# A change to a kernel

A Trainium2 kernel in raw Bass. Each change is traced through the code before it is run; then its result is given, and at the end why.

## The inputs

From the reference program:

~~~python
D_MODEL = 1024
BATCH = 1
SEQ = 256
DEPTH = 2
GRID_W = 64
CTX_LEN = 256
N_MIXERS = 3
NORM_EPS = 1e-6
CHUNK = 64
GLA_HEADS = 4
GLA_KEY = D_MODEL // 2
GLA_VAL = D_MODEL
GLA_DK = GLA_KEY // GLA_HEADS
GLA_DV = GLA_VAL // GLA_HEADS
GLA_RANK = 16
GLA_GATE_NORM = 16.0
GLA_IN = 2 * GLA_KEY + 2 * GLA_VAL + 2 * GLA_RANK
RW_HEAD = 64
RW_HEADS = D_MODEL // RW_HEAD
RW_DECAY_LORA = 64
RW_A_LORA = 64
RW_G_LORA = 160
RW_GN_EPS = 64e-5
MB_INNER = 2 * D_MODEL
MB_HEADDIM = 64
MB_HEADS = MB_INNER // MB_HEADDIM
MB_GROUPS = 4
MB_HPG = MB_HEADS // MB_GROUPS
MB_STATE = 128
MB_BC = MB_GROUPS * MB_STATE
MB_CONV_W = 5
MB_CONV_CH = MB_INNER + 2 * MB_BC
MB_IN = 2 * MB_INNER + 2 * MB_BC + 2 * MB_HEADS
D_FF = 2816
N_EXPERTS = 8
TOP_K = 2
D_FF_EXPERT = 3584
N_GLA = len(range(0, DEPTH, N_MIXERS))
N_RWKV = len(range(1, DEPTH, N_MIXERS))
N_MAMBA = len(range(2, DEPTH, N_MIXERS))
N_DENSE = len(range(0, DEPTH, 2))
N_MOE = len(range(1, DEPTH, 2))
~~~

The reference program's inputs, by name, type and shape:

~~~text
x: float32 [1, 256, 1024]
c: float32 [1, 1024]
ctx: float32 [1, 256, 1024]
c_ctx: float32 [1024]
mod_w: float32 [2, 1024, 6144]
mod_b: float32 [2, 6144]
norm_g: float32 [2, 4, 1024]
gla_w_in: float32 [1, 1024, 3104]
gla_w_g2: float32 [1, 2, 16, 512]
gla_b_g: float32 [1, 2, 512]
gla_norm_g: float32 [1, 256]
gla_w_out: float32 [1, 1024, 1024]
rw_mu: float32 [1, 6, 1024]
rw_w_rkv: float32 [1, 3, 1024, 1024]
rw_w_o: float32 [1, 1024, 1024]
rw_w0: float32 [1, 2, 1024]
rw_w1: float32 [1, 2, 1024, 64]
rw_w2: float32 [1, 2, 64, 1024]
rw_a0: float32 [1, 2, 1024]
rw_a1: float32 [1, 2, 1024, 64]
rw_a2: float32 [1, 2, 64, 1024]
rw_g1: float32 [1, 1024, 160]
rw_g2: float32 [1, 160, 1024]
rw_k_k: float32 [1, 1024]
rw_k_a: float32 [1, 1024]
rw_r_k: float32 [1, 16, 64]
rw_ln_g: float32 [1, 1024]
rw_ln_b: float32 [1, 1024]
mb_w_in: float32 [0, 1024, 5184]
mb_conv_w: float32 [0, 5, 3072]
mb_conv_b: float32 [0, 3072]
mb_dt_bias: float32 [0, 2, 32]
mb_a_log: float32 [0, 2, 32]
mb_d: float32 [0, 32]
mb_norm_g: float32 [0, 2048]
mb_w_out: float32 [0, 2048, 1024]
ff_w_gu: float32 [1, 1024, 5632]
ff_w_d: float32 [1, 2816, 1024]
moe_router: float32 [1, 1024, 8]
moe_w_gu: float32 [1, 8, 1024, 7168]
moe_w_d: float32 [1, 8, 3584, 1024]
~~~

## The kernel

This version passes the check below. Parts that the changes do not touch are left out, as marked.

~~~python
import concourse.bass as bass
from concourse import mybir
from contextlib import ExitStack
import numpy as np
F32 = mybir.dt.float32
ALU = mybir.AluOpType
ACT = mybir.ActivationFunctionType
AX = mybir.AxisListType
P = 128
D = 1024
KT = D // P
SEG = 256
TOK = 2 * SEG
CH = 64
NCH = TOK // CH
EPS = 1e-6
GH, GDK, GDV, GRANK = 4, 128, 256, 16
# ... lines 18 to 20 left out
RING = 6
SLOT = 2048
PACKS = [[("mod_b", 96), ("c", 8), ("c_ctx", 8), ("gla_b_g", 8), ("gla_norm_g", 2)],
         [("norm_g", 64), ("rw_mu", 48), ("rw_w0", 16)],
         [("rw_a0", 16), ("rw_k_k", 8), ("rw_k_a", 8), ("rw_r_k", 8), ("rw_ln_g", 8), ("rw_ln_b", 8)]]
VEC = {}
# ... lines 27 to 29 left out
        VEC[_name] = _n * P + _row
        _row += _rows
HP = D // P
SC = SEG // CH
GW = 64
GRK = 160
DECAY = float(np.exp(-0.5))
N_MASKS = 2 * (5 + 6 * 2 * 2)
NE, FE = 8, 3584
# ... lines 39 to 41 left out
GCOLS = 896
# ... lines 43 to 47 left out
def hybrid_backbone(nc, A, out):
    ctx = ExitStack()
    with ctx:
        def sb(name, cols):
            return ctx.enter_context(nc.sbuf_tensor(name, [P, cols], F32))
        def sem(name):
            return ctx.enter_context(nc.semaphore(name))
        X = sb("x_stream", KT * TOK)[:, :].rearrange("p (k t) -> p k t", k=KT)
        ARENA = 32000
        ring_arena = sb("ring_arena", RING * SLOT + ARENA)
        ring, arena = ring_arena[:, 0:RING * SLOT], ring_arena[:, RING * SLOT:]
        vecs = sb("vecs", 3 * P)
# ... lines 60 to 67 left out
        sq = sb("sq", 2 * TOK)
        std = sb("std", TOK)
        rstd = sb("rstd", TOK)
        ntmp = sb("ntmp", 2 * TOK)
        banks = ctx.enter_context(nc.psum_tensor("banks", [P, 8 * 512], F32))
        ps = [banks[:, 512 * i:512 * i + 512] for i in range(8)]
        def at(off, *dims):
            n = 1
            for d in dims:
                n *= d
            assert off + n <= ARENA, (off, n)
            v = arena[:, off:off + n]
            if len(dims) == 2:
                return v.rearrange("p (a b) -> p a b", a=dims[0])
            if len(dims) == 3:
                return v.rearrange("p (a b c) -> p a b c", a=dims[0], b=dims[1])
            return v
# ... lines 85 to 89 left out
        K = at(6144, GH, TOK)
        V = at(8192, 4, GVAL)
        O1 = at(8192, KT, TOK)
        R = at(12288, KT, TOK)
# ... lines 94 to 103 left out
        ST = at(20480, 2, GDV)
        KC = at(29248, GH, TOK)
        QD, KI = [QF, Q], [KF, K]
        csil = [at(31744, KT, 32), at(22528, KT, 32)]
        mod_rows = [ntmp[:, 512 * (r % 2):512 * (r % 2) + 512] if r < 3 else at(21504 + 512 * (r % 2), 512) for r in range(6)]
        H2 = at(0, KT, TOK)
        HID = at(4096, FT, TOK)
        SIL = at(15360, 4, TOK)
        O2 = at(17408, KT, TOK)
        KK, KEY = at(0, SC, HP, CH), at(2048, SC, HP, CH)
        AA = [at(4096 + 2048 * d, SC, HP, CH) for d in range(2)]
# ... lines 115 to 122 stand in the diff
        LW1, LA1, LG1 = at(25088, KT, P), at(26112, KT, P), at(27136, KT, GRK)
        LW2, LA2 = at(28416, D), at(29440, D)
        G1 = at(30464, SEG)
        G2 = masks2[0:GRK - P, 0:SEG]
        LM = [[at(30720 + 64 * (2 * m + q), CH) for q in range(2)] for m in range(6)]
        STRICT = [at(30720 + 64 * (12 + q), CH) for q in range(2)]
# ... lines 129 to 144 stand in the diff
            WORK[d]["e2"] = WORK[d]["sum"]
            WORK[d]["e3"] = X[:, :, CH * (2 + d):CH * (2 + d) + CH]
            WORK[d]["ST"] = X[:, :, CH * d:CH * d + CH]
        U1 = at(4096, SC, HP, CH)
        GW2A, GW2B = at(18432, D), at(19456, D)
        O3 = at(20480, KT, SEG)
# ... lines 151 to 174 left out
        S = {n: sem(n) for n in (
# ... lines 176 to 194 left out
        def second_items(eng, item):
            eng.wait_ge(S["route"], 1)
            with eng.Fori(0, MORE_ITEMS) as x:
                over = eng.value_load(more_i[0:1, bass.ds(x, 1)], min_val=0, max_val=1)
                n = eng.value_load(more_i[0:1, bass.ds(x + MORE_ITEMS, 1)], min_val=NE, max_val=NE + MORE_ITEMS)
                with eng.If(over > 0):
                    item(x, n)
# ... lines 202 to 207 stand in the diff
            return slice(SEG * sg, SEG * sg + SEG)
# ... lines 209 to 214 stand in the diff
        gu_in = [sem(f"gu_in{i}") for i in range(GU_RING)]
        wd_in = [sem(f"wd_in{i}") for i in range(WD_RING)]
        N_SMALL = 2
        def cols256(w, n, width=256):
            v = w.rearrange("(k p) n -> p k n", p=P)
            return [v[:, :, i * 256:i * 256 + width] for i in range(n)]
        chunks, frees, first = [], [], {}
        def stream(name, views, said, start, step):
            first[name] = len(chunks)
            for i, v in enumerate(views):
                chunks.append(v)
                frees.append((S[said], start + step * (i + 1)))
# ... lines 227 to 241 left out
        ffa, ffb = cols256(A["ff_w_gu"][0][:, 0:DFF], 11), cols256(A["ff_w_gu"][0][:, DFF:2 * DFF], 11)
# ... lines 243 to 245 left out
        stream("ff_d", [A["ff_w_d"][0].rearrange("(k p) n -> p k n", p=P)[:, 2 * i:2 * i + 2, :] for i in range(11)], "ffd", 0, 1)
        stream("mod5", mod_rounds(1, 2), "mod_mm", 40, 1)
        rkv = A["rw_w_rkv"][0]
        PJ1 = [49, 49 + 50]
        PROJ_END = [49 + 50, 49 + 50 + 60]
        KEY_PJ = [p + 34 for p in PJ1]
        MIX_DONE = [PJ1[sg] + n for sg, ns in enumerate(((1, 18, 42, 50), (1, 18, 42, 50, 58, 60))) for n in ns]
        for sg in range(2):
            for n, name in ((1, "k"), (2, "v"), (0, "r"))[:2 + sg]:
# ... lines 255 to 270 stand in the diff
            def value(self, lat, i, name):
                n = len(self.steps[lat])
# ... lines 273 to 279 stand in the diff
            return v.rearrange("p (k n) -> p k n", k=k)
        def arrived(eng, cid):
            eng.wait_ge(w_in[cid % RING], 16 * (cid // RING + 1))
        block = ctx.enter_context(nc.Block())
        @block.sync
        def _(sp):
            for n, name in enumerate(("ctx", "x")):
                sp.dma_start(x_tm[:, 2 * n:2 * n + 2, :],
                             A[name][0].rearrange("(t p) d -> p t d", p=P)).then_inc(S["x_in"], 16)
            for n, pack in enumerate(PACKS):
                row = 0
                for name, rows in pack:
                    v = A[name]
# ... lines 293 to 296 left out
                    sp.dma_start(packs[row:row + rows, n, :], v.rearrange("(r c) -> r c", c=P)).then_inc(S["vec_in"], 16)
                    row += rows
            for cid, src in enumerate(chunks):
                if cid >= RING:
                    sp.wait_ge(*frees[cid - RING])
                for lat, name in enumerate(("rw_k1", "rw_o")):
                    if cid == first[name]:
                        for d in range(2):
                            sp.wait_ge(dv_s[d], DVS.before(lat, SC))
                kk, cc = src.shape[1], src.shape[2]
                dst = ring[:, (cid % RING) * SLOT:(cid % RING) * SLOT + kk * cc].rearrange("p (k n) -> p k n", k=kk)
                sp.dma_start(dst, src).then_inc(w_in[cid % RING], 16)
                if cid == RING - 1:
# ... lines 310 to 312 left out
                    for d in range(2):
                        sp.dma_start(W2[16 * d:16 * d + 16, d, :], A["gla_w_g2"][0, d]).then_inc(S["small_in"], 16)
            gu, wd = A["moe_w_gu"][0], A["moe_w_d"][0]
            def expert(e, n):
                for g in range(GROUPS):
                    for half in range(2):
                        col = half * FE + GCOLS * g
                        for kp in range(4):
                            u = 8 * g + 4 * half + kp
                            src = gu[e, 256 * kp:256 * kp + 256, col:col + GCOLS].rearrange("(k p) n -> p k n", p=P)
                            sp.wait_ge(S["gu_used"], GU_UNITS * n + u + 1)
                            sp.dma_start(gu_slots[u % GU_RING].rearrange("p (k n) -> p k n", k=2), src).then_inc(gu_in[u % GU_RING], 16)
                for u in range(WD_UNITS):
                    src = wd[e, SEG * u:SEG * u + SEG, :].rearrange("(k p) n -> p k n", p=P)
# ... lines 327 to 338 left out
        def _(pool):
            g = nc.gpsimd
            n = [0]
            def link(ins):
                n[0] += 1
                ins.then_inc(S["p_chain"], 1)
                pool.wait_ge(S["p_chain"], n[0])
# ... lines 346 to 367 left out
            for q in range(2):
                rows = slice(CH * q, CH * q + CH)
                def select(v, op, base, mult, pattern):
                    g.affine_select(out=v[rows], in_=v[rows], compare_op=op, fill=0.0, base=base,
                                    pattern=pattern, channel_multiplier=mult).then_inc(S["masks1"], 1)
                    count[0] += 1
# ... lines 374 to 380 stand in the diff
                    link(g.memset(HEAD_ONES[CH:P, CH:P], 1.0))
                select(STRICT[0], ALU.is_gt, 0, -1, [[1, CH]])
                select(STRICT[1], ALU.is_gt, 0, 1, [[-1, CH]])
                select(INCL[0], ALU.is_ge, 0, -1, [[1, CH]])
                select(INCL[1], ALU.is_ge, 0, 1, [[-1, CH]])
                select(EYE2, ALU.is_equal, 0, 1, [[-1, CH]])
                for m in range(6):
                    h, b, nb = 2 ** m, 2 ** (m + 1), CH // 2 ** (m + 1)
                    for w in range(2):
                        cols = LM[m][w].rearrange("p (n z) -> p n z", z=b)
                        link(g.memset(cols[rows, :, (0 if w == 0 else h):(h if w == 0 else b)], 0.0))
# ... lines 392 to 395 left out
            for sg in range(2):
                if sg == 1:
                    for d in range(2):
                        pool.wait_ge(pe_s[d], PES.before(0, SC))
                        pool.wait_ge(dv_s[d], DVS.before(0, SC))
                for dst, src in ([(LW1[:, :, CH * d:CH * d + CH], A["rw_w1"][0, d].rearrange("(k p) n -> p k n", p=P)) for d in range(2)]
# ... lines 402 to 405 left out
                    pool.dma_start(dst, src).then_inc(S["rw_small"], 16)
            for d in range(2):
                pool.wait_ge(pe_s[d], all_scanned)
                pool.wait_ge(dv_s[d], DVS.before(1, SC))
            pool.dma_start(GW2A[:, :], A["rw_g2"][0, 0:P, :]).then_inc(S["rw_small"], 16)
            pool.dma_start(GW2B[0:GRK - P, :], A["rw_g2"][0, P:GRK, :]).then_inc(S["rw_small"], 16)
            pool.wait_ge(S["post_done"], 3 * KT)
            pool.dma_start(RT[:, :, :], A["moe_router"][0].rearrange("(k p) n -> p k n", p=P)).then_inc(S["rt_in"], 16)
# ... lines 414 to 427 left out
        def _(pe):
# ... lines 429 to 436 left out
            for n, pack in enumerate(PACKS):
                rows = sum(r for _, r in pack)
# ... lines 439 to 453 left out
            def mod_select(r, bank):
                pe.wait_ge(S["mod_copy"], r + 1)
                pick = ident[:, :].rearrange("p (j b) -> p j b", b=32)[:, :, 0:2]
# ... lines 457 to 533 left out
            pe.wait_ge(S["pj_out"], tile[0])
# ... lines 535 to 623 left out
            def mix(sg):
                pe.wait_ge(S["mix_ready"], jn[0] + 1)
# ... lines 626 to 632 left out
            def segment(sg):
                norm_stats(4 + sg, SEG)
                pe.wait_ge(S["rw_small"], 16 * 7 * (sg + 1))
                for w1, w2, hid in ((LW1, LW2, WL), (LA1, LA2, AL)):
                    hidden(w1, P, mix(sg))
                    pe.wait_ge(S["pj_out"], tile[0])
# ... lines 639 to 642 left out
                project(first[f"rw_k{sg}"], mix(sg), SEG, 4)
                for p in range(HP):
# ... lines 645 to 647 left out
                    T.matmul(ps[6 + p % 2][:, 0:SEG], HEAD_ONES[:, :], sq[:, (p % 2) * TOK:(p % 2) * TOK + SEG],
                             start=True, stop=True).then_inc(S["kn_mm"], 1)
                project(first[f"rw_v{sg}"], mix(sg), SEG, 4)
                if sg:
                    project(first["rw_r1"], mix(sg), SEG, 4)
                    src = mix(sg)
                    hidden(LG1[:, :, 0:P], P, src)
                    hidden(LG1[:, :, P:GRK], GRK - P, src)
# ... lines 656 to 712 stand in the diff
                    pe.wait_ge(S["st_zero"], 2)
                for i in range(SC):
                    scan(sg, i)
            for d in range(2):
                pe.wait_ge(dv_s[d], DVS.before(1, SC))
            for p in range(HP):
# ... lines 719 to 721 left out
                T.matmul(by_chunk(ps[p % 2]), HEAD_ONES[:, :], U1[:, :, p, :], start=True, stop=True).then_inc(S["b_mm"], 1)
            for p in range(HP):
                if p >= 2:
                    pe.wait_ge(S["mean_sub"], p - 1)
                T.matmul(by_chunk(ps[2 + p % 2]), HEAD_ONES[:, :], YY[:, :, p, :], start=True, stop=True).then_inc(S["mean_mm"], 1)
# ... lines 727 to 749 left out
            pe.wait_ge(S["pj_out"], tile[0])
# ... lines 751 to 785 left out
            def item(n):
# ... lines 787 to 795 left out
                for g in range(GROUPS):
                    for half in range(2):
                        pe.wait_ge(S["sil" if half == 0 else "hh"], 2 * GROUPS * n + 2 * g)
                        for kp in range(4):
# ... lines 800 to 804 left out
                            for c, kk in [(c, kk) for c in range(GT_N) for kk in range(2)]:
                                bank = ps[2 * half + c // 4]
                                for h in range(2):
                                    ins = T.matmul(bank[CH * h:CH * h + CH, (c % 4) * CAP:(c % 4) * CAP + CAP],
                                                   w[:, kk, c * P + CH * h:c * P + CH * h + CH], XG[:, 2 * kp + kk, :],
                                                   start=(kp == 0 and kk == 0 and c % 4 == 0), stop=(kp == 3 and kk == 1),
                                                   skip_group_check=True)
# ... lines 812 to 842 left out
        def _(act):
            C = nc.scalar
            n_link = [0]
            def link(ins):
                n_link[0] += 1
                ins.then_inc(S["s_chain"], 1)
                act.wait_ge(S["s_chain"], n_link[0])
# ... lines 850 to 856 left out
            def modulate(m, dst, layer, sub, segs):
                for k in range(KT):
                    act.wait_ge(S["nt_ready"], KT * m + k + 1)
                    for q, sg in enumerate(segs):
                        ins = C.activation(dst[:, k, q * SEG:(q + 1) * SEG],
                                           ntmp[:, (k % 2) * TOK + q * SEG:(k % 2) * TOK + (q + 1) * SEG], ACT.Identity,
                                           scale=pre_gain(layer, sub, k, sg), bias=mod(layer, 3 * sub, k, sg))
# ... lines 864 to 876 left out
            def empty(dst, func=ACT.Copy, rows=P, width=TOK, **kw):
# ... lines 878 to 880 left out
                src = ps[n % 6][0:rows, 0:width]
                if len(dst.shape) == 3:
                    src = src.rearrange("p (c t) -> p c t", c=SC)
# ... lines 884 to 889 left out
            def prep(d, between):
# ... lines 891 to 893 left out
                for h in range(GH):
                    col = VEC["gla_b_g"] + GH * d + h
                    empty(LA[:, h, :], ACT.Identity, bias=vecs[:, col:col + 1])
                act.wait_ge(S["pj_out"], tile[0])
# ... lines 898 to 934 left out
            act.wait_ge(S["pj_out"], tile[0])
# ... lines 936 to 939 left out
            for p in range(FT // 2):
                for j in range(2):
# ... lines 942 to 945 left out
                    C.activation(SIL[:, n % 4, :], ps[4 * (p % 2) + j][:, :], ACT.Silu).then_inc(S["ff_sil"], 1)
            act.wait_ge(S["ffd"], FT // 2)
            for k in range(KT):
                C.copy(O2[:, k, :], ps[k][:, :]).then_inc(S["ffd_out"], 1)
# ... lines 950 to 953 left out
            def norm_root(sg, p):
                act.wait_ge(S["kn_max"], HP * sg + p + 1)
                q = slice((p % 2) * TOK, (p % 2) * TOK + SEG)
                C.activation(ntmp[:, q], ntmp[:, q], ACT.Sqrt).then_inc(S["kn_sqrt"], 1)
            def segment(sg):
# ... lines 959 to 961 left out
                for hid, func, base, dst in ((WL, ACT.Tanh, "rw_w0", SG), (AL, ACT.Copy, "rw_a0", AA)):
                    empty(hid[:, :], func, width=SEG)
                    for d in range(2):
                        for p in range(HP):
                            col = VEC[base] + HP * d + p
                            empty(pairs(dst[d], p), ACT.Sigmoid, width=SEG, bias=vecs[:, col:col + 1])
                for p in range(HP):
# ... lines 969 to 972 left out
                    col = VEC["rw_k_k"] + p
                    C.activation(sq[:, (p % 2) * TOK:(p % 2) * TOK + SEG], ps[n % 6][:, 0:SEG], ACT.Square,
                                 scale=vecs[:, col:col + 1]).then_inc(S["k_sq"], 1)
                    empty(pairs(KEY, p), width=SEG)
# ... lines 977 to 980 left out
                for p in range(HP):
                    empty(pairs(VT, p), width=SEG)
                if sg:
                    for p in range(HP):
                        empty(pairs(RR, p), width=SEG)
                    empty(G1[:, :], ACT.Sigmoid, width=SEG)
# ... lines 987 to 1028 stand in the diff
                    act.wait_ge(dv_s[d], DVS.before(sg, SC))
            for p in range(HP):
                act.wait_ge(S["mean_sub"], p + 1)
                if p >= 2:
                    act.wait_ge(S["var_mm"], p - 1)
                C.activation(sq[:, (p % 2) * TOK:(p % 2) * TOK + SEG], pairs(YY, p), ACT.Square).then_inc(S["var_sq"], 1)
# ... lines 1035 to 1037 left out
                C.activation(std[:, 0:SEG], ps[4 + p % 2][:, 0:SEG], ACT.Sqrt, scale=1.0 / CH, bias=64e-5).then_inc(S["var_std"], 1)
            for k in range(KT):
                empty(O3[:, k, :], width=SEG)
            act.wait_ge(S["pj_out"], tile[0])
# ... lines 1042 to 1045 left out
            for n in range(4):
                act.wait_ge(S["h_tm"], n + 1)
                C.copy(HTM[:, n // 2, 512 * (n % 2):512 * (n % 2) + 512], ps[n][:, :]).then_inc(S["h_tm_out"], 1)
            act.wait_ge(S["ex_in"], 1)
            C.activation(EXL[:, :, :], EXL[:, :, :], ACT.Exp).then_inc(S["ex_out"], 1)
            def item(n):
                for q in range(2):
                    act.wait_ge(S["xg"], 2 * n + q + 1)
                    C.copy(XG[:, 4 * q:4 * q + 4, :], ps[4 + q][:, 0:4 * CAP].rearrange("p (a b) -> p a b", a=4))                        .then_inc(S["xg_out"], 1)
                for g in range(GROUPS):
                    act.wait_ge(S["gu_used"], GU_RING + GU_UNITS * n + 8 * g + 4)
                    act.wait_ge(S["hh"], 2 * GROUPS * n + 2 * g)
                    C.activation(SX[:, 0:4, :], ps[0][:, 0:4 * CAP].rearrange("p (a b) -> p a b", a=4), ACT.Silu).then_inc(S["sil"], 1)
                    C.activation(SX[:, 4:7, :], ps[1][:, 0:3 * CAP].rearrange("p (a b) -> p a b", a=3), ACT.Silu).then_inc(S["sil"], 1)
                act.wait_ge(S["pwt"], n + 1)
                C.copy(PWT[0:CAP, :], ps[4][0:CAP, 0:SEG]).then_inc(S["pwt_out"], 1)
                act.wait_ge(S["wd_used"], WD_RING + WD_UNITS * (n + 1))
                for h in range(2):
                    C.copy(YS[0:CAP, 512 * h:512 * h + 512], ps[6 + h][0:CAP, :]).then_inc(S["yd_out"], 1)
# ... lines 1065 to 1069 left out
            for n in range(4):
                act.wait_ge(S["out_t"], n + 1)
                C.copy(OT[:, n // 2, 512 * (n % 2):512 * (n % 2) + 512], ps[n][:, :]).then_inc(S["out_c"], 1)
        @block.vector
        def _(dve):
            Vv = nc.vector
            n_link = [0]
            def link(ins):
                n_link[0] += 1
                ins.then_inc(S["v_chain"], 1)
                dve.wait_ge(S["v_chain"], n_link[0])
# ... lines 1081 to 1126 left out
            for n in range(3):
                rows = sum(r for _, r in PACKS[n])
# ... lines 1129 to 1259 left out
            def segment(sg):
                normalise(4 + sg, 2 + sg, X[:, :, tok_cols(sg)], SEG)
                dve.wait_ge(S["h_ready"], KT * (3 + sg))
                shift(sg)
                for j in (1, 4, 2, 3, 0, 5)[:4 + 2 * sg]:
                    n = jn[0]
                    jn[0] += 1
                    if n >= 2:
                        dve.wait_ge(S["pj"], MIX_DONE[n - 2])
                    for k in range(KT):
                        col = VEC["rw_mu"] + KT * j + k
                        ins = Vv.scalar_tensor_tensor(XJ[n % 2][:, k, :], XX[:, k, :], vecs[:, col:col + 1], HS[:, k, :],
                                                      ALU.mult, ALU.add)
# ... lines 1273 to 1278 stand in the diff
                for p in range(HP + 1):
                    if p < HP:
                        q = slice((p % 2) * TOK, (p % 2) * TOK + SEG)
                        dve.wait_ge(S["kn_mm"], HP * sg + p + 1)
                        if p >= 2:
                            dve.wait_ge(S["kn_rcp"], HP * sg + p - 1)
                        Vv.tensor_scalar(ntmp[:, q], ps[6 + p % 2][:, 0:SEG], 1e-24, None, ALU.max).then_inc(S["kn_max"], 1)
                    if p >= 1:
# ... lines 1287 to 1290 left out
                        Vv.reciprocal(rstd[:, 0:SEG], ntmp[:, q]).then_inc(S["kn_rcp"], 1)
                        dve.wait_ge(S["kn_rcp"], HP * sg + o + 1)
                        dve.wait_ge(S["pj_out"], KEY_PJ[sg] + o + 1)
                        col = VEC["rw_k_k"] + o
# ... lines 1295 to 1297 left out
            def pick(v, d, g):
                return v[:, g % SC if d == 0 else SC - 1 - g % SC, :, :]
            def sums(g):
                for d in range(2):
                    w = WORK[d]
                    sg_c = pick(SG[d], d, g).rearrange("p a b -> p (a b)")
                    run = w["sum"].rearrange("p a b -> p (a b)")
                    if d == 1:
                        sg_c, run = sg_c[:, ::-1], run[:, ::-1]
                    Vv.tensor_tensor_scan(run, chunk_reset[:, :], sg_c, 0.0, ALU.mult, ALU.add).then_inc(pre_v[d], 1)
                for d in range(2):
                    w = WORK[d]
                    dve.wait_ge(pre_v[d], 3 * g + 1)
                    Vv.tensor_tensor(w[f"A{g % 2}"], w["sum"], pick(SG[d], d, g), ALU.subtract).then_inc(pre_v[d], 1)
            def removal(g):
                for d in range(2):
                    dve.wait_ge(pre_s[d], 3 * g + 1)
                    e1 = WORK[d][f"A{g % 2}"]
# ... lines 1316 to 1325 stand in the diff
                    for c, n in what:
                        dve.wait_ge(c.sems[d], c.value(lat, i, n))
                    dve.wait_ge(dv_s[d], DVS.before(lat, i) + said[d])
                def said_one(d):
                    said[d] += 1
                said = [0, 0]
                def mult(d, dst, a, b, *what):
                    need(d, *what)
                    Vv.tensor_tensor(dst, a, b, ALU.mult).then_inc(dv_s[d], 1)
                    said_one(d)
                def add(d, dst, a, b, *what):
# ... lines 1337 to 1389 stand in the diff
                if sg == 0:
# ... lines 1391 to 1414 stand in the diff
            for p in range(HP):
                dve.wait_ge(S["b_mm"], p + 1)
                Vv.tensor_tensor(VT[:, :, p, :], VT[:, :, p, :], bank3(p % 2), ALU.mult).then_inc(S["b_out"], 1)
            for p in range(HP):
                dve.wait_ge(S["mean_mm"], p + 1)
                Vv.scalar_tensor_tensor(YY[:, :, p, :], bank3(2 + p % 2), -1.0 / CH, YY[:, :, p, :],
                                        ALU.mult, ALU.add).then_inc(S["mean_sub"], 1)
            for p in range(HP):
                y = YY[:, :, p, :]
                dve.wait_ge(S["var_std"], p + 1)
                link(Vv.reciprocal(rstd[:, 0:SEG], std[:, 0:SEG]))
                Vv.tensor_tensor(y, y, rstd[:, 0:SEG].rearrange("p (c t) -> p c t", c=SC), ALU.mult).then_inc(S["yn"], 1)
# ... lines 1427 to 1515 left out
~~~

## The check

Each version is built for the chip and then run in the instruction-level simulator with its race detector on. The run must end, and the outputs must be finite and agree with the reference within bounds. A version can fail by a data race, a semaphore race, a deadlock, NaN or inf, wrong values, a read of memory that it has not written, or a refusal by the build. The simulator fills memory that was never written with NaN and refuses most reads of bytes that still belong to an earlier tile.

## Change 1, to the kernel above

~~~diff
--- before.py
+++ after.py
@@ -115,8 +115,10 @@
         SG = [at(8192 + 2048 * d, SC, HP, CH) for d in range(2)]
         VT = at(12288, SC, HP, CH)
         RR = at(14336, SC, HP, CH)
-        YY = at(16384, SC, HP, CH)
+        YY = at(22528, SC, HP, CH)
         XX = at(16384, KT, SEG)
+        KD = [at(16384, SC, HP, CH), KEY]
+        KD_TMP = at(18432, SC, HP, CH)
         HS = at(18432, KT, SEG)
         XJ = [at(20480 + 2048 * n, KT, SEG) for n in range(2)]
         WL, AL = at(24576, SEG), at(24832, SEG)
@@ -129,16 +131,14 @@
         INCL = [at(30720 + 64 * (14 + q), CH) for q in range(2)]
         EYE2 = at(30720 + 64 * 16, CH)
         HEAD_ONES = at(31808, P)
-        PC = [at(31936 + 8 * d, HP) for d in range(2)]
-        KAM = at(31952, HP)
+        PC = [[at(31936 + 8 * (2 * q + d), HP) for d in range(2)] for q in range(2)]
+        KAM = at(31968, HP)
         def by_pair(v):
             return v.rearrange("p (a b) -> p a b", a=HP)
-        scan_tiles = [by_pair(arena[:, 18432 + 512 * n:18432 + 512 * n + 512]) for n in range(22)]
+        scan_tiles = [by_pair(arena[:, 18432 + 512 * n:18432 + 512 * n + 512]) for n in range(22) if not 8 <= n < 12]
         scan_tiles += [by_pair(ring[:, 512 * n:512 * n + 512]) for n in range(RING * SLOT // 512)]
-        scan_tiles += [by_pair(v[:, 512 * n:512 * n + 512]) for v in (sq, ntmp) for n in range(2)]
         WORK = []
-        SCAN_NAMES = ("B", "K", "T", "TT", "X", "A0", "A1", "R", "Bt", "Kt", "Vt", "Lak", "Mrb", "Mrk", "W", "SA",
-                      "NT1", "NT2", "NT3", "NT4", "NT5", "t", "kka")
+        SCAN_NAMES = ("B", "K", "T", "TT", "X", "A0", "A1", "R0", "R1", "Bt", "Kt", "Vt", "Lak", "Mrb", "Mrk", "W", "SA", "NT")
         for d in range(2):
             WORK.append(dict(zip(SCAN_NAMES, scan_tiles[d::2])))
             WORK[d]["sum"] = by_pair((std, rstd)[d][:, :])
@@ -202,6 +202,11 @@
             return eng.value_load(more_i[0:1, 2 * MORE_ITEMS:2 * MORE_ITEMS + 1], min_val=NE, max_val=NE + MORE_ITEMS)
         def two_banks(b):
             return banks[:, 512 * b:512 * b + 1024].rearrange("p (a b) -> p a b", a=HP)
+        def scan_bank(d, pair, half):
+            v = banks[:, 512 * (4 * d + 2 * pair):512 * (4 * d + 2 * pair) + 1024]
+            return v.rearrange("p (g s a b) -> p g s a b", g=2, s=2, a=4)[:, :, half]
+        def by_bank(v):
+            return v.rearrange("p (g a) b -> p g a b", g=2)
         def by_chunk(bank):
             return bank[:, 0:SEG].rearrange("p (c t) -> p c t", c=SC)
         def tok_cols(sg):
@@ -209,6 +214,7 @@
         pe_s = [sem(f"scan_pe{d}") for d in range(2)]
         dv_s = [sem(f"scan_dve{d}") for d in range(2)]
         ac_s = [sem(f"scan_act{d}") for d in range(2)]
+        fr_s = [sem(f"scan_front{d}") for d in range(2)]
         pre_v = [sem(f"pre_dve{d}") for d in range(2)]
         pre_s = [sem(f"pre_act{d}") for d in range(2)]
         w_in = [sem(f"w_in{i}") for i in range(RING)]
@@ -255,16 +261,15 @@
                 stream(f"rw_{name}{sg}", cols256(rkv[n], 4), "pj", PJ1[sg] + 34 + 8 * "kvr".index(name), 2)
         stream("rw_o", cols256(A["rw_w_o"][0], 4), "pj", PROJ_END[1], 2)
         levels = range(1, 6)
-        PE_STEPS, DV_STEPS, AC_STEPS = [], [], []
+        PE_STEPS, DV_STEPS, AC_STEPS, FR_STEPS = [], [], [], []
         for lat in range(2):
-            PE_STEPS.append(["Vt", "NT", "Lak"] + ["Mrb", "Mrk"] * lat + ["Bt", "Kt", "T0"]
-                            + [x for l in levels for x in [f"X{l}"] + [f"TX{l}"] * (l < 5) + [f"TXT{l}"]]
-                            + ["W", "SA"] + ["y"] * lat + ["U"])
-            DV_STEPS.append(["kka", "B"] + ["R"] * lat + ["PC", "t1", "t2", "t3", "K", "TT0", "TT", "NT1", "Lak"]
-                            + ["Mrb", "Mrk"] * lat
-                            + ["NT2", "NT3", "NT4", "NT5"] + [x for l in levels for x in [f"T{l}"] * (l < 5) + [f"TT{l}"]]
-                            + ["y"] * lat + ["U", "ST"])
-            AC_STEPS.append(["Vt", "Bt", "Kt", "T0"] + [f"X{l}" for l in levels] + ["W", "SA"])
+            PE_STEPS.append(["NT", "Vt", "N", "Lak"] + ["Mrb", "Mrk"] * lat + ["Bt", "TT0", "X1", "TX1", "Kt"]
+                            + [x for l in range(1, 4) for x in (f"TT{l}", f"X{l + 1}", f"TX{l + 1}")]
+                            + ["TT4", "X5", "TXT5", "W high", "W", "SA"] + ["y high", "y"] * lat + ["U"])
+            DV_STEPS.append(["-N", "Lak", "T0"] + ["Mrb", "Mrk"] * lat
+                            + [x for l in range(1, 5) for x in (f"X{l}", f"T{l}")] + ["X5", "TT5"] + ["y"] * lat + ["U", "ST"])
+            AC_STEPS.append(["NT", "Vt", "TT0", "Bt"] + ["Kt"] + ["TT1", "TT2", "TT3", "TT4", "W", "SA"])
+            FR_STEPS.append(["B", "K"] + ["R"] * lat + ["PC"])
         class Steps:
             def __init__(self, steps, sems):
                 self.steps, self.sems = steps, sems
@@ -273,7 +278,7 @@
                 return SC * len(self.steps[0]) * lat + i * n + self.steps[lat].index(name) + 1
             def before(self, lat, i):
                 return SC * len(self.steps[0]) * lat + i * len(self.steps[lat])
-        PES, DVS, ACS = Steps(PE_STEPS, pe_s), Steps(DV_STEPS, dv_s), Steps(AC_STEPS, ac_s)
+        PES, DVS, ACS, FRS = Steps(PE_STEPS, pe_s), Steps(DV_STEPS, dv_s), Steps(AC_STEPS, ac_s), Steps(FR_STEPS, fr_s)
         all_scanned = SC * (len(PE_STEPS[0]) + len(PE_STEPS[1]))
         def slot(cid, k):
             v = ring[:, (cid % RING) * SLOT:(cid % RING + 1) * SLOT]
@@ -374,7 +379,9 @@
                     pool.wait_ge(S["masks1"], count[0])
                 if q == 0:
                     count = [0]
-                    for v in [x for m in LM for x in m] + STRICT + INCL + [EYE2]:
+                    for v in [x for m in LM for x in m]:
+                        link(g.memset(v, -1.0))
+                    for v in STRICT + INCL + [EYE2]:
                         link(g.memset(v, 1.0))
                     link(g.memset(HEAD_ONES[:, :], 0.0))
                     link(g.memset(HEAD_ONES[0:CH, 0:CH], 1.0))
@@ -656,57 +663,91 @@
                 pe.wait_ge(S["pj_out"], tile[0])
                 pe.wait_ge(S["kn_done"], HP * (sg + 1))
             def scan(lat, i):
-                bank = [ps[4 * d:4 * d + 4] for d in range(2)]
+                w = WORK
+                both = range(2)
                 rows = [slice(0, CH), slice(CH, P)]
-                both = range(2)
-                w = WORK
-                def heads(d, b, terms, need):
+                def wait_for(d, need):
                     for c, n in need:
                         pe.wait_ge(c.sems[d], c.value(lat, i, n))
+                def head(d, pair, half, p, lhs, rhs, home, start, stop):
+                    bank = ps[4 * d + 2 * pair + p // 4]
+                    col = 256 * half + CH * (p % 4)
+                    for r in range(2):
+                        o = r if home or p < 4 else 1 - r
+                        ins = T.matmul(bank[rows[o], col:col + CH], lhs[rows[r], p, :],
+                                       EYE2[rows[r], :] if rhs is None else rhs[rows[r], p, :],
+                                       start=start, stop=stop, skip_group_check=True)
+                    return ins
+                def swapped(d, pair, half, terms, need):
+                    wait_for(d, need)
+                    for p in range(4):
+                        for q, (lhs, rhs) in enumerate(terms):
+                            for g in range(2):
+                                ins = head(d, pair, half, p + 4 * g, lhs, rhs, False, p == 0 and q == 0, q == len(terms) - 1)
+                    ins.then_inc(pe_s[d], 1)
+                def home(d, pair, half, lhs, rhs, need):
+                    wait_for(d, need)
                     for p in range(HP):
+                        ins = head(d, pair, half, p, lhs, rhs, True, p % 4 == 0, True)
+                    ins.then_inc(pe_s[d], 1)
+                def home_and_swapped(d, pair, half, name, first, terms, need):
+                    wait_for(d, need)
+                    for p in range(4, HP):
+                        ins = head(d, pair, half, p, *first, True, p == 4, False)
+                    ins.then_inc(pe_s[d], 1)
+                    for p in range(4):
+                        head(d, pair, half, p, *first, True, p == 0, False)
+                    wait_for(d, [(PES, name)])
+                    for p in range(4):
                         for q, (lhs, rhs) in enumerate(terms):
-                            for r in rows:
-                                ins = T.matmul(bank[d][b][r, p * CH:p * CH + CH], lhs[r, p, :],
-                                               EYE2[r, :] if rhs is None else rhs[r, p, :],
-                                               start=(q == 0), stop=(q == len(terms) - 1))
+                            for g in range(2):
+                                ins = head(d, pair, half, p + 4 * g, lhs, rhs, False, False, q == len(terms) - 1)
                     ins.then_inc(pe_s[d], 1)
                 A = [w[d][f"A{i % 2}"] for d in both]
+                R = [w[d][f"R{i % 2}"] for d in both]
+                done = [DVS.before(lat, i) for d in both]
                 for d in both:
-                    heads(d, 3, [(VT[:, i if d == 0 else SC - 1 - i], None)], [])
+                    pe.wait_ge(pre_v[d], 3 * (SC * lat + i) + 3)
+                    if lat and i:
+                        pe.wait_ge(dv_s[d], done[d] - 2)
+                    swapped(d, 0, 0, [(w[d]["B"], A[d])], [(FRS, "B")])
+                    swapped(d, 0, 1, [(VT[:, i if d == 0 else SC - 1 - i], None)], [])
                 for d in both:
-                    heads(d, 0, [(w[d]["B"], A[d])], [(DVS, "B")])
-                    heads(d, 1, [(w[d]["K"], A[d])], [(DVS, "K")])
+                    if i:
+                        pe.wait_ge(dv_s[d], done[d] - 1)
+                    swapped(d, 1, 0, [(A[d], w[d]["B"])], [])
+                    swapped(d, 1, 1, [(w[d]["K"], A[d])], [(FRS, "K")])
                 if lat:
                     for d in both:
-                        heads(d, 2, [(w[d]["B"], w[d]["R"])], [])
-                        heads(d, 3, [(w[d]["K"], w[d]["R"])], [(ACS, "Vt")])
+                        swapped(d, 0, 0, [(w[d]["B"], R[d])], [(ACS, "Vt"), (FRS, "R")])
+                        swapped(d, 0, 1, [(w[d]["K"], R[d])], [])
                 for d in both:
-                    heads(d, 1, [(w[d]["B"], None)], [(DVS, "Lak")])
-                    heads(d, 2, [(w[d]["K"], None)], [(DVS, "Mrb")] if lat else [])
+                    swapped(d, 1, 1, [(w[d]["B"], None)], [(DVS, "Lak")])
                 for d in both:
-                    heads(d, 3, [(w[d]["TT"], None)], [(DVS, "Mrk")] if lat else [(DVS, "TT"), (ACS, "Vt")])
-                for l in levels:
+                    swapped(d, 1, 0, [(w[d]["T"], None)], [(DVS, "T0")])
+                for d in both:
+                    swapped(d, 0, 0, [(w[d]["NT"], w[d]["T"])], [(DVS, "Mrk")] if lat else [(ACS, "Vt")])
+                for l in range(1, 5):
                     for d in both:
-                        if l == 1:
-                            heads(d, 0, [(w[d]["NT1"], w[d]["T"])], [(DVS, "NT5"), (ACS, "T0")])
-                        else:
-                            heads(d, 0, [(w[d][f"NT{l}"], w[d]["T"])], [(DVS, f"T{l - 1}")])
+                        swapped(d, 1, 0, [(w[d]["TT"], w[d]["X"])], [(DVS, f"X{l}"), (ACS, "Bt" if l == 1 else f"TT{l - 1}")])
+                    if l == 1:
+                        for d in both:
+                            swapped(d, 0, 1, [(w[d]["K"], None)], [])
                     for d in both:
-                        if l < 5:
-                            heads(d, 1, [(w[d]["TT"], w[d]["X"])], [(ACS, f"X{l}")] + ([(DVS, f"TT{l - 1}")] if l > 1 else []))
-                            heads(d, 2, [(w[d]["X"], w[d]["TT"])], [])
-                        else:
-                            heads(d, 2, [(w[d]["X"], w[d]["TT"])], [(ACS, "X5"), (DVS, "TT4")])
+                        swapped(d, 1, 1, [(w[d]["T"], None)], [(DVS, f"T{l}")])
+                        swapped(d, 0, 0, [(w[d]["NT"], w[d]["T"])], [(ACS, "Kt")])
                 for d in both:
-                    pe.wait_ge(dv_s[d], DVS.before(lat, i))
-                    heads(d, 3, [(A[d], w[d]["ST"]), (w[d]["Lak"], w[d]["Vt"])], [])
+                    home(d, 1, 0, w[d]["X"], w[d]["TT"], [(DVS, "X5"), (ACS, "TT4")])
                 for d in both:
-                    heads(d, 0, [(w[d]["TT"], w[d]["W"])], [(ACS, "W"), (DVS, "TT5")])
+                    pe.wait_ge(dv_s[d], done[d])
+                    home_and_swapped(d, 0, 0, "W high", (A[d], w[d]["ST"]), [(w[d]["Lak"], w[d]["Vt"])], [])
+                for d in both:
+                    swapped(d, 1, 0, [(w[d]["TT"], w[d]["W"])], [(ACS, "W"), (DVS, "TT5")])
                 for d in both:
                     if lat:
-                        heads(d, 1, [(w[d]["ST"], w[d]["R"]), (w[d]["SA"], w[d]["Mrb"]), (w[d]["Vt"], w[d]["Mrk"])],
-                              [(ACS, "SA")])
-                    heads(d, 2, [(w[d]["Bt"], w[d]["SA"]), (w[d]["Kt"], w[d]["Vt"])], [(ACS, "SA")])
+                        home_and_swapped(d, 0, 0, "y high", (w[d]["ST"], R[d]), [(w[d]["SA"], w[d]["Mrb"]), (w[d]["Vt"], w[d]["Mrk"])],
+                                         [(ACS, "SA")])
+                    swapped(d, 1, 0, [(w[d]["Bt"], w[d]["SA"]), (w[d]["Kt"], w[d]["Vt"])], [(ACS, "SA")])
             for sg in range(2):
                 segment(sg)
                 if sg == 0:
@@ -987,42 +1028,45 @@
                     empty(G2, ACT.Sigmoid, rows=GRK - P, width=SEG)
                 act.wait_ge(S["pj_out"], tile[0])
                 act.wait_ge(S["kn_done"], HP * (sg + 1))
-            def before_scan(g):
-                for d in range(2):
-                    w = WORK[d]
-                    act.wait_ge(pre_v[d], 3 * g + 2)
-                    e1 = w[f"A{g % 2}"]
-                    C.activation(e1, e1, ACT.Exp, scale=-DECAY).then_inc(pre_s[d], 1)
-                    C.activation(w["e3"], w["sum"], ACT.Exp, scale=DECAY).then_inc(pre_s[d], 1)
-                    act.wait_ge(pre_s[d], 3 * g + 2)
-                    C.activation(w["e2"], w["sum"], ACT.Exp, scale=-DECAY).then_inc(pre_s[d], 1)
+            def exp1(d, g):
+                act.wait_ge(pre_v[d], 3 * g + 2)
+                e1 = WORK[d][f"A{g % 2}"]
+                C.activation(e1, e1, ACT.Exp, scale=-DECAY).then_inc(pre_s[d], 1)
+            def exp3(d, g):
+                if g:
+                    act.wait_ge(fr_s[d], FRS.before(g // SC, g % SC))
+                C.activation(WORK[d]["e3"], WORK[d]["sum"], ACT.Exp, scale=DECAY).then_inc(pre_s[d], 1)
+            def exp2(d, g):
+                act.wait_ge(pre_s[d], 3 * g + 2)
+                C.activation(WORK[d]["e2"], WORK[d]["sum"], ACT.Exp, scale=-DECAY).then_inc(pre_s[d], 1)
             def scan(lat, i):
-                def step(d, dst, src, func, scale, need):
+                def step(d, dst, src, scale, need):
                     for c, n in need:
                         act.wait_ge(c.sems[d], c.value(lat, i, n))
-                    C.activation(dst, src, func, scale=scale).then_inc(ac_s[d], 1)
-                def bk(d, b):
-                    return ps[4 * d + b][:, :].rearrange("p (a b) -> p a b", a=HP)
+                    C.activation(by_bank(dst), src, ACT.Copy, scale=scale).then_inc(ac_s[d], 1)
                 w = WORK
                 for d in range(2):
-                    step(d, w[d]["Vt"], bk(d, 3), ACT.Copy, 1.0, [(PES, "Vt")])
+                    step(d, w[d]["NT"], scan_bank(d, 0, 0), 1.0, [(PES, "Vt")])
+                    step(d, w[d]["Vt"], scan_bank(d, 0, 1), 1.0, [])
                 for d in range(2):
-                    step(d, w[d]["Bt"], bk(d, 1), ACT.Copy, 1.0, [(PES, "Bt")])
-                    step(d, w[d]["Kt"], bk(d, 2), ACT.Copy, 1.0, [(PES, "Kt")])
+                    step(d, w[d]["TT"], scan_bank(d, 1, 0), 1.0, [(PES, "TT0")])
+                    step(d, w[d]["Bt"], scan_bank(d, 1, 1), 1.0, [])
                 for d in range(2):
-                    step(d, w[d]["T"], bk(d, 3), ACT.Copy, 1.0, [(PES, "T0")])
-                for l in levels:
+                    step(d, w[d]["Kt"], scan_bank(d, 0, 1), 1.0, [(PES, "Kt")])
+                for l in range(1, 5):
                     for d in range(2):
-                        step(d, w[d]["X"], bk(d, 0), ACT.Copy, -1.0, [(PES, f"X{l}")])
-                    if l == 3 and i < SC - 1:
-                        before_scan(SC * lat + i + 1)
+                        step(d, w[d]["TT"], scan_bank(d, 1, 1), 1.0, [(PES, f"TT{l}")])
+                        if l > 1 and i < SC - 1:
+                            (exp1, exp3, exp2)[l - 2](d, SC * lat + i + 1)
                 for d in range(2):
-                    step(d, w[d]["W"], bk(d, 3), ACT.Copy, -1.0, [(PES, "W")])
+                    step(d, w[d]["W"], scan_bank(d, 0, 0), -1.0, [(PES, "W")])
                 for d in range(2):
-                    step(d, w[d]["SA"], bk(d, 0), ACT.Copy, 1.0, [(PES, "SA")])
+                    step(d, w[d]["SA"], scan_bank(d, 1, 0), 1.0, [(PES, "SA")])
             for sg in range(2):
                 segment(sg)
-                before_scan(SC * sg)
+                for exp in (exp1, exp3, exp2):
+                    for d in range(2):
+                        exp(d, SC * sg)
                 for i in range(SC):
                     scan(sg, i)
                 for d in range(2):
@@ -1273,6 +1317,21 @@
                     ins.then_inc(S["mix_ready"], 1)
                     if j == 3:
                         keys(sg)
+                directions(sg)
+            def directions(sg):
+                def flat(v):
+                    return v[:, :, :, :].rearrange("p c a b -> p (c a b)")
+                dve.wait_ge(S["mix_ready"], 4 + 6 * sg)
+                dve.wait_ge(S["pj_out"], KEY_PJ[sg] + HP)
+                for dst, a in ((KD[0], AA[0]), (KD_TMP, AA[1])):
+                    for p in range(HP):
+                        k = VEC["rw_k_a"] + p
+                        ins = Vv.tensor_scalar(dst[:, :, p, :], a[:, :, p, :], vecs[:, k:k + 1], KAM[:, p:p + 1], ALU.mult, ALU.add)
+                link(ins)
+                Vv.tensor_tensor(flat(KD[0]), flat(KD[0]), flat(KEY), ALU.mult)
+                link(Vv.tensor_tensor(flat(AA[0]), flat(AA[0]), flat(KK), ALU.mult))
+                Vv.tensor_tensor(flat(KEY), flat(KEY), flat(KD_TMP), ALU.mult)
+                link(Vv.tensor_tensor(flat(AA[1]), flat(AA[1]), flat(KK), ALU.mult))
             def keys(sg):
                 if sg == 0:
                     link(Vv.tensor_scalar(KAM[:, :], vecs[:, VEC["rw_k_a"]:VEC["rw_k_a"] + HP], -1.0, 1.0, ALU.mult, ALU.add))
@@ -1316,10 +1375,8 @@
                     Vv.tensor_tensor(e1, pick(KK, d, g), e1, ALU.mult).then_inc(pre_v[d], 1)
             def scan(lat, i):
                 w = WORK
-                def bk(d, b):
-                    return ps[4 * d + b][:, :].rearrange("p (a b) -> p a b", a=HP)
                 def over(v):
-                    return v.unsqueeze(1).to_broadcast([P, HP, CH])
+                    return v.unsqueeze(1).unsqueeze(1).to_broadcast([P, 2, 4, CH])
                 def vec(v):
                     return v.unsqueeze(2).to_broadcast([P, HP, CH])
                 def need(d, *what):
@@ -1337,53 +1394,47 @@
                     need(d, *what)
                     Vv.tensor_tensor(dst, a, b, ALU.add).then_inc(dv_s[d], 1)
                     said_one(d)
-                ka = vecs[:, VEC["rw_k_a"]:VEC["rw_k_a"] + HP]
                 for d in range(2):
-                    dve.wait_ge(pe_s[d], PES.before(lat, i))
-                for d in range(2):
-                    dve.wait_ge(pre_v[d], 3 * (SC * lat + i) + 3)
-                    mult(d, w[d]["kka"], pick(KK, d, i), pick(AA[d], d, i))
-                    dve.wait_ge(pre_s[d], 3 * (SC * lat + i) + 3)
-                    mult(d, w[d]["B"], w[d]["kka"], w[d]["e3"])
-                    if lat:
-                        mult(d, w[d]["R"], pick(RR, d, i), w[d]["e2"])
-                    need(d)
-                    Vv.tensor_copy(PC[d], w[d]["e2"][:, :, CH - 1 if d == 0 else 0]).then_inc(dv_s[d], 1)
-                    said_one(d)
-                for d in range(2):
-                    mult(d, w[d]["t"], pick(AA[d], d, i), vec(ka))
-                    add(d, w[d]["t"], w[d]["t"], vec(KAM))
-                    mult(d, w[d]["t"], w[d]["t"], pick(KEY, d, i))
-                    mult(d, w[d]["K"], w[d]["t"], w[d]["e3"])
-                for d in range(2):
-                    mult(d, w[d]["TT"], bk(d, 0), over(LM[0][d]), (PES, "NT"))
-                    need(d)
-                    Vv.tensor_tensor(w[d]["TT"], over(EYE2), w[d]["TT"], ALU.subtract).then_inc(dv_s[d], 1)
-                    said_one(d)
-                    mult(d, w[d]["NT1"], bk(d, 0), over(LM[1][d]))
-                    mult(d, w[d]["Lak"], bk(d, 1), over(STRICT[d]), (PES, "Lak"))
+                    t = by_bank(w[d]["T"])
+                    mult(d, t, scan_bank(d, 1, 0), over(LM[0][1 - d]), (PES, "Lak"))
+                    mult(d, by_bank(w[d]["Lak"]), scan_bank(d, 1, 1), over(STRICT[d]))
+                    add(d, t, t, over(EYE2))
                 if lat:
                     for d in range(2):
-                        mult(d, w[d]["Mrb"], bk(d, 2), over(INCL[d]), (PES, "Mrb"))
-                        mult(d, w[d]["Mrk"], bk(d, 3), over(INCL[d]), (PES, "Mrk"))
-                for l in levels:
-                    if l == 1:
-                        for n in range(2, 6):
-                            for d in range(2):
-                                mult(d, w[d][f"NT{n}"], bk(d, 0), over(LM[n][d]))
+                        mult(d, by_bank(w[d]["Mrb"]), scan_bank(d, 0, 0), over(INCL[d]), (PES, "Mrk"))
+                        mult(d, by_bank(w[d]["Mrk"]), scan_bank(d, 0, 1), over(INCL[d]))
+                g = SC * lat + i + 1
+                for l in range(1, 6):
                     for d in range(2):
-                        if l < 5:
-                            add(d, w[d]["T"], w[d]["T"], bk(d, 1), (PES, f"TX{l}"))
-                        add(d, w[d]["TT"], w[d]["TT"], bk(d, 2), (PES, f"TXT{l}"))
-                    if l == 2 and i < SC - 1:
-                        sums(SC * lat + i + 1)
+                        mult(d, by_bank(w[d]["X"]), scan_bank(d, 0, 0), over(LM[l][1 - d]), (PES, f"X{l}"))
+                    for d in range(2):
+                        t = by_bank(w[d]["T" if l < 5 else "TT"])
+                        add(d, t, t, scan_bank(d, 1, 0), (PES, f"TX{l}" if l < 5 else "TXT5"))
+                    if l == 1 and i < SC - 1:
+                        sums(g)
                     if l == 3 and i < SC - 1:
-                        removal(SC * lat + i + 1)
+                        removal(g)
+                if i < SC - 1:
+                    front(g)
                 for d in range(2):
                     if lat:
-                        add(d, pick(YY, d, i), pick(YY, d, i), bk(d, 1), (PES, "y"))
-                    add(d, w[d]["ST"], w[d]["ST"], bk(d, 2), (PES, "U"))
-                    mult(d, w[d]["ST"], w[d]["ST"], vec(PC[d]), (DVS, "U"))
+                        y = by_bank(pick(YY, d, i))
+                        add(d, y, y, scan_bank(d, 0, 0), (PES, "y"))
+                    st = by_bank(w[d]["ST"])
+                    add(d, st, st, scan_bank(d, 1, 0), (PES, "U"))
+                    mult(d, w[d]["ST"], w[d]["ST"], vec(PC[i % 2][d]), (DVS, "U"))
+            def front(g):
+                lat, i = g // SC, g % SC
+                for d in range(2):
+                    w = WORK[d]
+                    dve.wait_ge(pre_s[d], 3 * g + 3)
+                    if i:
+                        dve.wait_ge(pe_s[d], PES.value(lat, i - 1, "Kt"))
+                    Vv.tensor_tensor(w["B"], pick(AA[d], d, g), w["e3"], ALU.mult).then_inc(fr_s[d], 1)
+                    Vv.tensor_tensor(w["K"], pick(KD[d], d, g), w["e3"], ALU.mult).then_inc(fr_s[d], 1)
+                    if lat:
+                        Vv.tensor_tensor(w[f"R{i % 2}"], pick(RR, d, g), w["e2"], ALU.mult).then_inc(fr_s[d], 1)
+                    Vv.tensor_copy(PC[i % 2][d], w["e2"][:, :, CH - 1 if d == 0 else 0]).then_inc(fr_s[d], 1)
             for sg in range(2):
                 segment(sg)
                 dve.wait_ge(S["mix_ready"], 4 + 6 * sg)
@@ -1391,24 +1442,22 @@
                     for d in range(2):
                         Vv.memset(WORK[d]["ST"], 0.0).then_inc(S["st_zero"], 1)
                     dve.wait_ge(S["st_zero"], 2)
-                else:
-                    link(Vv.memset(YY[:, :, :, :], 0.0))
                 dve.wait_ge(S["pj_out"], PROJ_END[sg])
                 dve.wait_ge(S["kn_done"], HP * (sg + 1))
                 sums(SC * sg)
                 removal(SC * sg)
+                front(SC * sg)
+                if sg:
+                    link(Vv.memset(YY[:, :, :, :], 0.0))
                 for i in range(SC):
                     scan(sg, i)
             for d in range(2):
                 dve.wait_ge(dv_s[d], DVS.before(1, SC))
-            link(Vv.scalar_tensor_tensor(U1[:, :, :, :].rearrange("p c a b -> p (c a b)"),
-                                         AA[0][:, :, :, :].rearrange("p c a b -> p (c a b)"), -2.0,
-                                         AA[1][:, :, :, :].rearrange("p c a b -> p (c a b)"), ALU.add, ALU.add))
+            link(Vv.tensor_tensor(U1[:, :, :, :].rearrange("p c a b -> p (c a b)"),
+                                  KD[0][:, :, :, :].rearrange("p c a b -> p (c a b)"),
+                                  KD[1][:, :, :, :].rearrange("p c a b -> p (c a b)"), ALU.add))
             for p in range(HP):
-                u, k = U1[:, :, p, :], VEC["rw_k_a"] + p
-                link(Vv.tensor_scalar(u, u, vecs[:, k:k + 1], 2.0, ALU.mult, ALU.add))
-                link(Vv.tensor_tensor(u, u, KEY[:, :, p, :], ALU.mult))
-                k = VEC["rw_r_k"] + p
+                u, k = U1[:, :, p, :], VEC["rw_r_k"] + p
                 Vv.scalar_tensor_tensor(u, u, vecs[:, k:k + 1], RR[:, :, p, :], ALU.mult, ALU.mult).then_inc(S["u_ready"], 1)
             def bank3(b):
                 return ps[b][:, 0:SEG].rearrange("p (c t) -> p c t", c=SC)
~~~

### Trace

1. The hunks, in order.
 - Buffers: YY moves to 22528, KD[0] overlays XX (16384), KD_TMP overlays HS (18432), and PC is doubled with KAM at 31968.
 - Scan tiles skip n = 8..11, drop sq and ntmp, and carry 18 names.
 - `scan_bank` and `by_bank` give 256-column halves of a bank pair; `fr_s` is added.
 - The step lists are rewritten, with FR_STEPS new.
 - The LM masks are filled with -1.0.
 - PE `scan` is rewritten with `swapped`, `home` and `home_and_swapped`.
 - ACT splits `before_scan` into exp1, exp3 and exp2, and its copies change.
 - DVE gains `directions` and `front`; its `scan` and U1 change.

2. Space and aliasing. Arena tiles are 22 - 4 = 18 and ring tiles are 6*2048/512 = 24, so 42 in all and 21 per direction for 18 names. The first nine names (B..R1) are in the arena: B, K, T, TT at 18432..22528, then X..R1 at 24576..29696. YY at 22528..24576 is exactly the gap. PC ends at 31968 and KAM at 31976, below ARENA = 32000. The other nine names use 18 ring tiles.
 The sync engine holds `rw_k1` and `rw_o` for `DVS.before(lat, SC)`, whose last step follows PE's last "U". This closes.

3. Does YY collide with XJ[1], also at 22528? The memset now follows `dve.wait_ge(S["pj_out"], PROJ_END[sg])`, so the projections reading XJ[1] have been evacuated. The memset is linked. Lat 0 never touches YY. Later readers in omitted lines use the name, as far as is printed.

4. `directions` writes over XX and HS. It waits for `mix_ready` 4 + 6*sg (4 mixes, then 10), so every printed DVE read of XX and HS has finished. The wait `KEY_PJ[sg] + HP` is 34 evacuations (1+16+1+16) plus 8 KEY ones, so AA and KEY have landed. KK comes from DVE's own `keys`; could it be read stale? The link after the 16 tensor_scalar ops is on a later DVE instruction and lies before the KK reads. KD[0] reads KEY before KEY is overwritten. The last link precedes `front`.

5. Step counts. PE issues NT, Vt, N, Lak, [Mrb, Mrk], Bt, TT0, X1, TX1, Kt, TT1, X2, TX2, TT2, X3, TX3, TT3, X4, TX4, TT4, X5, TXT5, W high, W, SA, [y high, y], U: the list exactly. DVE issues -N, Lak, T0, [Mrb, Mrk], X1, T1, ..., X5, TT5, [y], U, ST: equal. ACT issues NT, Vt, TT0, Bt, Kt, TT1..TT4, W, SA: equal. `front` issues B, K, [R], PC: equal. pre_v and pre_s still move 3 per chunk.

6. Bank conflicts in pair 0, where both halves share banks. ACT reads NT only after PES "Vt", so both writes are done. Mrb, or X1 in lat 0, waits for ACS "Vt". DVE reads Mrb after "Mrk", and X1 then waits for DVS "Mrk". Kt follows TX1, which waited for DVS "X1". X2 waits for ACS "Kt". Each later X follows a TX that waited for the previous X read; W high follows TXT5, which waited for X5. SA waits for ACS "W". The next chunk's NT in lat 1 waits `done[d] - 2`, the y read.

7. Pair 1. Bt waits for DVS "Lak", after both DVE reads. ACT reads TT0 and Bt once TT0 is done, and Bt was issued earlier. TX1 waits for ACS "Bt"; TT1 waits for T1; TX2 waits for ACS "TT1". This repeats to TXT5, which waits for ACS "TT4". SA waits for TT5, U for ACS "SA", and the next N for `done[d] - 1`, the U read. Clean.

8. Do two row tiles write one bank and quadrant at once? The Trainium skill (PSUM) says that raises a collision. In `swapped`, the low bank takes r to r and the high bank r to 1-r, so each quadrant has one row tile. `home` turns the high bank to r to r. TXT5 is fenced by ACS "TT4" before it and by TT5 before SA. W high comes after X5 was read, and `wait_for(d, [(PES, name)])` stands before the swapped terms enter the high bank. The Trainium skill (TensorE) states that matmuls finish in program order, so the last increment covers the group. y high follows ACS "SA", itself after W.

9. Accumulation flags. One start falls at the first head of each bank and row half; later heads find clear bits and overwrite, and second terms add. Does the second half's start damage the first half? The Trainium skill (PSUM) says only bits are cleared, and the first half is complete with no further adds. In `home_and_swapped`, all home heads precede the swapped terms, with starts at p = 4 and p = 0.

10. Row layout of heads 4..7. A, B, K, R and ST are home; NT, Vt, N, Lak, Bt, Kt, Mrb and Mrk come out swapped. T is swapped; TT = T transposed is home. X from NT and T is home; TX is swapped and adds to T. TXT5 by `home` is home and adds to TT. W is home from both terms, SA is swapped, and y and U are home, matching YY and ST. Consistent.

11. Algebra. T0 = I + (-mask)*(A^T B) is the transpose of the old TT0, if LM[m][1-d] is the transpose of LM[m][d]; part of that mask code is left out. X masks NT^T T after the product. T is block diagonal at size 2^l, so the kept block equals N21*T11. The sign moved from ACT's -1.0 into the mask. K = KEY*(a*k_a + 1 - k_a)*e3 and U1 = KD0 + KD1 equal the old formulas.

12. `front`, chunk 0 to 1: g = 1 waits pre_s 6 and PES "Kt" of chunk 0, past the last read of B and K. R and PC alternate, so y and ST still read the old ones. exp3 waits `FRS.before`, so e3 is not overwritten while B or K reads it. exp2 waits for exp3 before overwriting sum. In the last trip nothing is issued ahead, and segment 1 restarts at g = 4 with fr_s at 12, which is 4*3. PC's read-after-write by ST has many waited DVE steps between.
 The removed `PES.before` wait is replaced: the previous ST followed PES "U", PE's last step.

13. Deadlock. `sums` runs after T1; exp1 needs TT2, after T2; `removal` after T3 needs exp1; exp3 follows TT3 and exp2 follows TT4, both needing DVE steps already issued ahead of `front`. PE's next NT needs FRS "B", and `front` needs only Kt and exp2 of the current chunk. No cycle.

14. Operands. `by_bank` views and the broadcast mask have three free dimensions, and each DVE operation has at most one PSUM input. Columns stay within one bank per matmul.

15. No fault is established. The riskiest access is the home write into the high bank before the swapped terms; the wait on "W high" or "y high" closes it. What remains open is the omitted mask lines and the build's view of the three-dimensional patterns. The forecast is a pass.

Verdict before the run: it passes the check (chance of passing: 84 in 100).

### Result

The version passed the check. It also gave the right result on a Trainium2 chip.

## Why change 1 passed

A near version failed with a data race:

~~~text
RaceCondition: Single-core race (core 0)
WRITE(ring_arena) without proper synchronization with prior op READ(ring_arena) which is DVE instruction #597, but this WRITE is only synchronized with DVE instructions through #583.
[cut]
~~~

From that version to this one:

~~~diff
--- before.py
+++ after.py
@@ -1322,4 +1322,5 @@
                 def flat(v):
                     return v[:, :, :, :].rearrange("p c a b -> p (c a b)")
+                dve.wait_ge(S["mix_ready"], 4 + 6 * sg)
                 dve.wait_ge(S["pj_out"], KEY_PJ[sg] + HP)
                 for dst, a in ((KD[0], AA[0]), (KD_TMP, AA[1])):
~~~

The easiest place to break is `directions`. `KD = [at(16384, SC, HP, CH), KEY]` lies on XX, and `KD_TMP = at(18432, SC, HP, CH)` lies on HS. Its first loop overwrites exactly what the mix's `scalar_tensor_tensor` has just read from XX and HS.

`dve.wait_ge(S["mix_ready"], 4 + 6 * sg)` keeps it right. Each mix's last instruction increments that semaphore, so the value is 4 after segment 0's four mixes and 10 after segment 1's six more.

The near version lacks only this line. Its remaining wait, `KEY_PJ[sg] + HP`, proves that the key projection was evacuated, and so that its mix was read. Not all later mixes are covered: in segment 1, j = 0 and j = 5 come after `keys`.

The message fits: a write to `ring_arena` is ordered only through DVE #583, while #597 still counts as a reader. It does not name the writer's instruction or the segment; likely the writer is a `tensor_scalar` of `directions` and the reader a late mix. The rule is the message's: place on the same engine is not synchronization here. The Trainium skill (VectorE) measures stale same-engine read-after-write, not this write-after-read, so the near version's effect on a chip is open (not run).

The trace in hindsight. The forecast was right. Step 4 decided it: it names the overlay of XX and HS and closes it with `mix_ready` 4 + 6*sg, the line the near version lacks. Step 15 nevertheless put the greatest risk in the home writes to the high bank, not in this overlay. Recounted: 42 tiles, 21 per direction for 18 names; YY ends at 24576; KAM ends at 31976; 34 + 8 evacuations; `fr_s` at 12 on entering segment 1. Step 11 rested on mask code partly left out, and step 14 left the build's view of the patterns to the end; the passing build and the right result, on the chip too, settle both for this version.

To carry over. When a change lays a new tile over one that the same VectorE queue has just read, check that a wait covers the last such read, not just an earlier consumer's completion.
